# A change to a kernel

A Trainium2 kernel in raw Bass. Each change is traced through the code before it is run; then its result is given, and at the end why.

## The inputs

From the reference program:

~~~python
D_MODEL = 1024
BATCH = 1
SEQ = 512
DEPTH = 1
DEC_BATCH = 8
DEC_SEQ = 4
PAST_LEN = 2048
PAGE_SIZE = 128
HEAD_DIM = 64
ATTN_WIDTH = D_MODEL // 2
N_HEADS = ATTN_WIDTH // HEAD_DIM
CONV_WIDTH = D_MODEL - ATTN_WIDTH
CONV_K = 3
MIX_WIDTH = ATTN_WIDTH + CONV_WIDTH
IN_COLS = 3 * ATTN_WIDTH + 3 * CONV_WIDTH
BRANCHES = ((128, 1), (512, 4), (2048, 16))
W_MAX = 2048
Q_BLOCK = 128
ROPE_THETA = 10000.0
N_EXPERTS = 64
TOP_K = 8
N_GROUPS = 8
TOPK_GROUPS = 4
D_EXPERT = D_MODEL // 4
D_SHARED = D_EXPERT
ROUTED_SCALE = 2.5
MOE_BLOCK = 128
EPS = 1e-6
kernel_name = 'hymba_dilated_conv_moe_step'
_drawn_inputs = setup_inputs
def setup_inputs(seed: int = 0) -> dict:
    key = jax.random.key(seed)
    ks = jax.random.split(key, 24)
    def nrm(k, shape, scale):
        return jax.random.normal(k, shape, jnp.float32) * scale
    d = D_MODEL
    buf = min(W_MAX, PAST_LEN)
    return {
        'x_prompt': nrm(ks[0], (BATCH, SEQ, d), 1.0),
        'x_sample': nrm(ks[1], (DEC_BATCH, DEC_SEQ, d), 1.0),
        'c_prompt': nrm(ks[2], (BATCH, d), 1.0),
        'c_sample': nrm(ks[3], (DEC_BATCH, d), 1.0),
        'cache_k': nrm(ks[4], (DEPTH, DEC_BATCH, buf, N_HEADS, HEAD_DIM), 1.0),
        'cache_v': nrm(ks[5], (DEPTH, DEC_BATCH, buf, N_HEADS, HEAD_DIM), 1.0),
        'state_conv': nrm(ks[6], (DEPTH, DEC_BATCH, CONV_K - 1, CONV_WIDTH), 1.0),
        'w_ada': nrm(ks[7], (DEPTH, d, 6 * d), 0.5 * d ** -0.5),
        'b_ada': nrm(ks[8], (DEPTH, 6 * d), 0.02),
        'w_in': nrm(ks[9], (DEPTH, d, IN_COLS), d ** -0.5),
        'conv_w': nrm(ks[10], (DEPTH, CONV_K, CONV_WIDTH), CONV_K ** -0.5),
        'g_attn_out': 1.0 + nrm(ks[11], (DEPTH, ATTN_WIDTH), 0.02),
        'g_conv_out': 1.0 + nrm(ks[12], (DEPTH, CONV_WIDTH), 0.02),
        'w_out': nrm(ks[13], (DEPTH, MIX_WIDTH, d), MIX_WIDTH ** -0.5),
        'w_router': nrm(ks[14], (DEPTH, d, N_EXPERTS), d ** -0.5),
        'router_bias': nrm(ks[15], (DEPTH, N_EXPERTS), 0.01),
        'w_exp_gate': nrm(ks[16], (DEPTH, N_EXPERTS, d, D_EXPERT), d ** -0.5),
        'w_exp_up': nrm(ks[17], (DEPTH, N_EXPERTS, d, D_EXPERT), d ** -0.5),
        'w_exp_down': nrm(ks[18], (DEPTH, N_EXPERTS, D_EXPERT, d), D_EXPERT ** -0.5),
        'w_sh_gate': nrm(ks[19], (DEPTH, d, D_SHARED), d ** -0.5),
        'w_sh_up': nrm(ks[20], (DEPTH, d, D_SHARED), d ** -0.5),
        'w_sh_down': nrm(ks[21], (DEPTH, D_SHARED, d), D_SHARED ** -0.5),
        'g_final': 1.0 + nrm(ks[22], (d,), 0.02),
    }
def setup_inputs(seed=0):
    import zlib
    import numpy as np
    out = dict(_drawn_inputs(seed))
    spreads = {}
    factors = {'g_attn_out': 3.823, 'g_conv_out': 4.006, 'g_final': 2.812}
    for name, (base, spread) in spreads.items():
        noise = np.random.default_rng([zlib.crc32(name.encode()), seed]).standard_normal(out[name].shape)
        drawn = base * np.exp(spread * noise) if base else spread * noise
        out[name] = jnp.asarray(drawn.astype(out[name].dtype))
    for name, factor in factors.items():
        out[name] = (out[name] * factor).astype(out[name].dtype)
    return out
~~~

## The kernel

This version passes the check below. Parts that the changes do not touch are left out, as marked.

~~~python
import numpy as np
from contextlib import ExitStack
import concourse.bass as bass
from concourse import mybir
F32 = mybir.dt.float32
BF16 = mybir.dt.bfloat16
I32 = mybir.dt.int32
U32 = mybir.dt.uint32
ALU = mybir.AluOpType
ACT = mybir.ActivationFunctionType
AX = mybir.AxisListType
P = 128
# ... lines 13 to 15 left out
NS = DEC_B * DEC_T
NTOK = SEQ + NS
NPT = SEQ // P
NT = NPT + 1
HEADS, HD = 8, 64
W = HEADS * HD
# ... lines 22 to 47 left out
A_SEL = A_BD + W
A_END = A_SEL + 2 * NS
def rows(t):
    return P if t < NPT else NS
def branch_count(dist):
    n = np.zeros(dist.shape, np.float32)
    for w, d in BRANCHES:
        n += (dist >= 0) & (dist <= w) & (dist % d == 0)
    return n
def constants():
    p = np.arange(P)
    c = np.zeros((P, C_END), np.float32)
    c[:, C_ID:C_ID + P] = np.eye(P)
    c[:, C_IOTA:C_IOTA + P] = p[None]
    c[:, C_ROUND:C_ROUND + P] = LANE * (p[None] // 2)
    c[:, C_TRI:C_TRI + P] = p[:, None] < p[None]
    c[:, C_ONE:C_ONE + P] = 1
    g = np.arange(NGRP)
    c[:, C_LOW:C_LOW + 64] = (g[None] < g[:, None]).ravel()[None]
    for t in range(NT):
        c[:, C_VALID + t] = p < rows(t)
        c[:, C_LP + 5 * t + 0] = p
        c[:, C_LP + 5 * t + 1] = P * t - OUTSIDE
        c[:, C_LP + 5 * t + 3] = TOPK * p
        c[:, C_LP + 5 * t + 4] = TOPK * (P * t - OUTSIDE)
    c[:, C_POW] = -0.5
    c[:, C_FOLD:C_FOLD + NS] = p[:, None] % NS == np.arange(NS)[None]
    c[:, C_MOD] = p % QUEUES
    for n in range(2):
        c[:, C_DIV + n] = (p + n * P) // QUEUES
    c[:, C_TRIP:C_TRIP + TRIPS] = QUEUES * np.arange(TRIPS)[None]
    c[:, C_CQ:C_CQ + QUEUES] = LANE * np.arange(QUEUES)[None]
    a = np.zeros((P, A_END), np.float32)
    for n, diff in enumerate(range(NPT - 1, -1, -1)):
        m = branch_count(P * diff + p[:, None] - p[None])
        a[:, A_PM + n * P:A_PM + (n + 1) * P] = m
    a[:, A_PN:A_PN + 512] = np.where(a[:, A_PM:A_PM + 512] > 0, 0, -1e30)
    pos = np.concatenate([(WIN0 + 4 * p[None] + np.arange(4)[:, None]).ravel(),
                          (16 * np.arange(SPARSE)[None] + np.arange(4)[:, None]).ravel()])
    q = p % DEC_T
    for grp in range(2):
        m = np.zeros((P, SK), np.float32)
        m[:, :len(pos)] = branch_count(PAST + q[:, None] - pos[None])
        batch = 4 * grp + p // 32
        kb, kt = np.arange(NS) // DEC_T, np.arange(NS) % DEC_T
        m[:, len(pos):] = branch_count(q[:, None] - kt[None]) * (kb[None] == batch[:, None])
        a[:, A_SM + grp * SK:A_SM + (grp + 1) * SK] = m
        a[:, A_SN + grp * SK:A_SN + (grp + 1) * SK] = np.where(m > 0, 0, -1e30)
        a[:, A_SEL + grp * NS:A_SEL + (grp + 1) * NS] = (batch * DEC_T + q)[:, None] == np.arange(NS)[None]
    a[:, A_BD:A_BD + W] = (np.arange(W)[None] // HD) == ((p % 32) // DEC_T)[:, None]
    half = HD // 2
    inv = (10000.0 ** (-np.arange(half) / half)).astype(np.float32)
    where = np.zeros((NT, P), np.float32)
    where[:NPT] = np.arange(SEQ).reshape(NPT, P)
    where[NPT, :NS] = PAST + np.arange(NS) % DEC_T
    ang = (where[:, :, None] * inv[None, None]).astype(np.float32)
    cos, sin = np.cos(ang).astype(np.float32), np.sin(ang).astype(np.float32)
    r = np.concatenate([np.concatenate([cos, cos], -1), np.concatenate([-sin, sin], -1)], 0)
    r = np.ascontiguousarray(r.transpose(1, 0, 2).reshape(P, 2 * NT * HD))
    return c, a, r
def layer(nc, io):
    ctx = ExitStack()
    def sem(name):
        return ctx.enter_context(nc.semaphore(name))
    def keep(name, shape, dt=F32):
        return ctx.enter_context(nc.sbuf_tensor("sb_" + name, shape, dt))
    psum = ctx.enter_context(nc.psum_tensor("psum", [P, 8, 512], F32))
    mod_rows = nc.dram_tensor("mod_rows", (1 + DEC_B, 6 * D), F32, kind="Internal").ap()
    h_rows = nc.dram_tensor("h_rows", (NTOK, D), F32, kind="Internal").ap()
    expert_rows = nc.dram_tensor("expert_rows", (NTOK * TOPK, D), F32, kind="Internal").ap()
    cst = keep("cst", [P, C_END])
    stream = keep("stream", [P, 96 * 256])
    convg = keep("convg", [P, WC, NTOK])
    attn_sq = keep("attn_sq", [P, NT])
    conv_r = keep("conv_r", [P, NT])
    attn = keep("attn", [P, NT, W])
    gains = keep("gains", [P, 2, WC])
    ident = cst[:, C_ID:C_ID + P]
    stored = sem("stored")
    n_stores = [0]
# ... lines 128 to 133 stand in the diff
        return mod_rows[1:1 + DEC_B, j * D:(j + 1) * D].unsqueeze(1).broadcast_to([DEC_B, DEC_T, D])
    last_in = sem("last_in")
    def stage_1():
        st = ExitStack()
        def tmp(name, shape, dt=F32):
            return st.enter_context(nc.sbuf_tensor("sb_" + name, shape, dt))
        k_sb, v_sb = keeps["k"], keeps["v"]
        q_sb = attn
        xh = tmp("xh", [P, NT, D])
        hT = tmp("hT", [P, KC, NTOK])
        up = tmp("up", [P, WC, 2 + SEQ])
        us = tmp("us", [P, WC, DEC_B, 2 + DEC_T])
        rope = tmp("rope", [P, 2, NT, HD])
        rot = tmp("rot", [P, 2, W])
        mod = tmp("mod", [P, 3, W])
        modT = tmp("modT", [P, 2, KC, 1 + DEC_B])
        part = tmp("part", [P, W])
        side = tmp("side", [P, 2, W])
        product = tmp("product", [P, WC, NS])
        c_sb = hT[0:1 + DEC_B, :, :].rearrange("p k n -> p (k n)")[:, 0:D]
        cT = tmp("cT", [P, KC, 32])
        c_tmp = [rot[:, 0, n * 128:n * 128 + KC * 9] for n in range(3)]
        convw = tmp("convw", [P, 3, WC])
        state = side[0:2 * DEC_B, 0, :]
        tail_rows = side[0:2 + 2 * DEC_B, 1, :]
        ss = tmp("ss", [P, 2, NT])
        cs = tmp("cs", [P, NT])
        tail = tmp("tail", [P, WC, 2 + 2 * DEC_B])
        slots = stream[:, :].rearrange("p (s n) -> p s n", s=6)
        slab = slots[:, 0:3, :].rearrange("p s (k n) -> p s k n", k=2)
        ring = slots[:, 3:6, :].rearrange("p s (k n) -> p s k n", k=KC)
        flat = xh[:, :, :].rearrange("p t n -> p (t n)")
        hcT = flat[:, 0:WC * NTOK].rearrange("p (c n) -> p c n", c=WC)
        convT = flat[:, WC * NTOK:2 * WC * NTOK].rearrange("p (c n) -> p c n", c=WC)
        def by_batch(x):
            return x.rearrange("p c (b t) -> p c b t", b=DEC_B)
        slab_in = [sem(f"s1_slab{i}") for i in range(3)]
        w_in = [sem(f"s1_w{i}") for i in range(3)]
        slab_used = sem("s1_slab_used")
        cst_in, c_in, bias_in, x_in, small_in = (sem(f"s1_{n}") for n in
                                                 ("cst_in", "c_in", "bias_in", "x_in", "small_in"))
        c_exp, turned, cT_ok = (sem(f"s1_{n}") for n in ("c_exp", "turned", "cT_ok"))
        TURN_C, TURN_STATE, TURN_MOD, TURN_TAIL = 1, 2, 3, 4
        mod_ok, mod_out, mt_ok = (sem(f"s1_{n}") for n in ("mod_ok", "mod_out", "mt_ok"))
        h_ok, hT_ps, hT_a, hT_v = (sem(f"s1_{n}") for n in ("h_ok", "hT_ps", "hT_a", "hT_v"))
        part_ps, part_ok, merged, merge_read = (sem(f"s1_{n}") for n in
                                                ("part_ps", "part_ok", "merged", "merge_read"))
        proj, qk_ok, v_ok = (sem(f"s1_{n}") for n in ("proj", "qk_ok", "v_ok"))
        cmm, hc_ok, gcb_ok = (sem(f"s1_{n}") for n in ("cmm", "hc_ok", "gcb_ok"))
        st_ok, pads = (sem(f"s1_{n}") for n in ("st_ok", "pads"))
        sq_ok, ssq_ps, tail_ok, tail_sb = (sem(f"s1_{n}") for n in
                                           ("sq_ok", "ssq_ps", "tail_ok", "tail_sb"))
        ms_ok, cms_ok, rs_ok = (sem(f"s1_{n}") for n in ("ms_ok", "cms_ok", "rs_ok"))
        v_step = sem("s1_v_step")
        order = [3, 5, 4, 0, 1, 2]
        ada_bank = (1, 2, 7)
        with nc.Block() as block:
            @block.sync
            def _(sp):
                def load_slab(n):
                    if n >= 3:
                        sp.wait_ge(slab_used, n - 2)
                    s, u = n // 4, n % 4
                    src = io["w_ada"][0][2 * u * P:2 * (u + 1) * P, s * 4 * W:(s + 1) * 4 * W]
                    sp.dma_start(slab[:, n % 3], src.rearrange("(k p) n -> p k n", p=P)).then_inc(slab_in[n % 3], 16)
                def load_block(j):
                    if j >= 3:
                        sp.wait_ge(cmm, WC * (j - 2))
                    src = io["w_in"][0][:, order[j] * W:(order[j] + 1) * W]
                    sp.dma_start(ring[:, j % 3], src.rearrange("(k p) n -> p k n", p=P)).then_inc(w_in[j % 3], 16)
                sp.dma_start(c_sb[0:1, :], io["c_prompt"]).then_inc(c_in, 16)
                sp.dma_start(c_sb[1:, :], io["c_sample"]).then_inc(c_in, 16)
                sp.dma_start(cst[:, :], io["cst"]).then_inc(cst_in, 16)
                sp.dma_start(xh[:, 0:NPT, :], io["x_prompt"][0].rearrange("(t p) n -> p t n", p=P)).then_inc(x_in, 16)
                sp.dma_start(xh[0:NS, NPT, :], io["x_sample"].rearrange("b t n -> (b t) n")).then_inc(x_in, 16)
                for n in range(4):
                    load_slab(n)
                for j in range(3):
                    load_block(j)
                for n in range(4, 8):
                    load_slab(n)
                load_block(3)
                for n in range(8, 11):
                    load_slab(n)
# ... lines 218 to 232 stand in the diff
                pool.memset(cT[:, :, :], 0.0).then_inc(pads, 1)
                pool.memset(v_sb[:, NPT, :], 0.0).then_inc(pads, 1)
                pool.memset(up[:, :, 0:2], 0.0).then_inc(pads, 1)
                pool.dma_start(rope[:, :, :, :], io["rope"].rearrange("p (a t n) -> p a t n", a=2, t=NT)).then_inc(small_in, 16)
                pool.dma_start(state[:, :], io["state_conv"].rearrange("a b t n -> (a b t) n")).then_inc(small_in, 16)
                for j in range(3):
                    pool.dma_start(convw[:, j, :], io["conv_w"][0, j].rearrange("(c p) -> p c", p=P),
                                   allow_slow_non_contiguous=True).then_inc(small_in, 16)
                for j, g in enumerate(("g_attn_out", "g_conv_out")):
                    pool.dma_start(gains[:, j, :], io[g][0].rearrange("(c p) -> p c", p=P),
                                   allow_slow_non_contiguous=True).then_inc(small_in, 16)
                pool.wait_ge(cst_in, 16)
                for ready, dst, src in ((ms_ok, ss[:, 0], ss[:, 1]), (cms_ok, conv_r, cs)):
                    pool.wait_ge(ready, 1)
                    for r, a, b in ((P, 0, NPT), (NS, NPT, NT)):
                        pool.tensor_tensor(dst[0:r, a:b], src[0:r, a:b], cst[0:r, C_POW:C_POW + 1].broadcast_to([r, b - a]), ALU.pow).then_inc(rs_ok, 1)
                pool.wait_ge(rs_ok, 4)
            @block.scalar
            def _(act):
                act.wait_ge(pads, 1)
                bias = io["b_ada"].rearrange("a (s j n) -> a s j n", s=3, j=4)
                for j in range(4):
                    act.dma_start(mod[32 * j:32 * j + 1 + DEC_B, :, :],
                                  bias[:, :, j, :].broadcast_to([1 + DEC_B, 3, W])).then_inc(bias_in, 16)
                act.wait_ge(turned, TURN_C)
                act.activation(c_tmp[0], psum[:, 0, 0:KC * 9], ACT.Exp, scale=-1.0).then_inc(c_exp, 1)
                def normalize(t):
                    r = rows(t)
                    act.activation(xh[0:r, t, :], xh[0:r, t, :], ACT.Copy, scale=ss[0:r, 0, t:t + 1]).then_inc(h_ok, 1)
                def take_hT(t):
                    act.wait_ge(hT_ps, 2 * t + 1)
                    act.copy(hT[:, 0:4, t * P:t * P + rows(t)],
                             psum[:, 3 + (2 * t) % 4, :].rearrange("p (k n) -> p k n", k=4)[:, :, 0:rows(t)]).then_inc(hT_a, 1)
                act.wait_ge(x_in, 32)
                act.wait_ge(rs_ok, 2)
                normalize(0)
                for t in range(NT):
                    if t + 1 < NT:
                        normalize(t + 1)
                    take_hT(t)
                act.wait_ge(hT_a, NT)
                act.wait_ge(hT_v, NT)
                act.wait_ge(mt_ok, 1)
                for k in range(1, KC, 2):
                    act.activation(hT[:, k, 0:SEQ], hT[:, k, 0:SEQ], ACT.Identity, bias=modT[:, 0, k, 0:1],
                                   scale=modT[:, 1, k, 0:1]).then_inc(hT_a, 1)
                def take_part(j):
                    act.wait_ge(part_ps, j + 1)
                    if j:
                        act.wait_ge(merged, j)
                    act.copy(part[:, :], psum[:, 5, :]).then_inc(part_ok, 1)
                def take_hc(m):
                    act.wait_ge(cmm, m + 1)
                    act.copy(hcT[:, m, 0:SEQ], psum[:, 3 + m % 2, :]).then_inc(hc_ok, 1)
                def keep_mod(s):
                    act.wait_ge(mod_ok, s + 1)
                    for j in range(4):
                        n = 4 * s + j
                        act.dma_start(mod_rows[:, n * 512:(n + 1) * 512], mod[32 * j:32 * j + 1 + DEC_B, s, :]).then_inc(mod_out, 16)
                take_hc(0)
                take_part(0)
                take_hc(1)
                act.wait_ge(merged, 1)
                act.copy(hcT[:, :, SEQ:], psum[:, 6, 0:WC * NS].rearrange("p (c n) -> p c n", c=WC)).then_inc(merge_read, 1)
                take_hc(2)
                take_hc(3)
                take_part(1)
                keep_mod(1)
                take_part(2)
                act.wait_ge(small_in, 7 * 16)
                act.wait_ge(merge_read, 3)
                for m in range(WC):
                    act.wait_ge(gcb_ok, WC + m + 1)
                    act.activation(hcT[:, m, :], convT[:, m, :], ACT.Square).then_inc(sq_ok, 1)
                    act.activation(convg[:, m, :], convT[:, m, :], ACT.Copy, scale=gains[:, 1, m:m + 1]).then_inc(sq_ok, 1)
                keep_mod(2)
                take_part(3)
                take_part(4)
                act.wait_ge(pads, 3)
                def take_v(t):
                    act.wait_ge(proj, 2 * NPT + t + 1)
                    act.copy(v_sb[:, t, :], psum[:, (2 * NPT + t) % 3, :]).then_inc(v_ok, 1)
# ... lines 315 to 318 left out
                act.copy(v_sb[0:NS, NPT, :], psum[0:NS, 6, :]).then_inc(v_ok, 1)
# ... lines 320 to 323 left out
            def _(v):
# ... lines 325 to 403 left out
                v.wait_ge(merge_read, 1)
                step(v.tensor_tensor(us[:, :, :, 2:], merge, hcs, ALU.mult))
                settle()
                v.sem_inc(merge_read, 1)
# ... lines 408 to 426 left out
                v.tensor_tensor(cq, merge, cq, ALU.mult).then_inc(merge_read, 1)
# ... lines 428 to 430 left out
                def rotate(dst, src, t):
                    r = rows(t)
                    src = src.rearrange("p (h d) -> p h d", h=HEADS)
# ... lines 434 to 439 left out
                    step(v.tensor_tensor(ra, src, cos, ALU.mult))
                    step(v.tensor_tensor(rb[:, :, 0:h], src[:, :, h:], sin[:, :, 0:h], ALU.mult))
                    step(v.tensor_tensor(rb[:, :, h:], src[:, :, 0:h], sin[:, :, h:], ALU.mult))
# ... lines 443 to 445 left out
                for j, dst in ((0, q_sb), (1, k_sb)):
# ... lines 447 to 454 left out
                    for t in range(NPT):
# ... lines 456 to 458 left out
                        v.sem_inc(qk_ok, 1)
                        if t == 1:
                            v.wait_ge(merged, 4 + j)
                            rotate(dst, psum[0:NS, 6, :], NPT)
                            v.sem_inc(merge_read, 1)
            @block.tensor
            def _(pe):
# ... lines 466 to 492 left out
                def merge_turned(j):
                    pe.wait_ge(part_ok, j + 1)
                    if j:
                        pe.wait_ge(merge_read, j)
# ... lines 497 to 499 left out
                def merge_rows(j):
                    pe.wait_ge(part_ok, j + 1)
                    pe.wait_ge(merge_read, j)
# ... lines 503 to 554 left out
                for j in range(3):
# ... lines 556 to 570 left out
                    for t in range(NPT):
                        i = j * NPT + t
                        if i >= 3:
                            if i - 3 < 2 * NPT:
                                pe.wait_ge(qk_ok, i - 2)
                            else:
                                pe.wait_ge(v_ok, i - 2 - 2 * NPT)
                        for k in range(KC):
                            last = pe.matmul(psum[:, i % 3, :], hT[:, k, t * P:(t + 1) * P], ring[:, n % 3, k, :],
                                             start=(k == 0), stop=(k == KC - 1))
                        last.then_inc(proj, 1)
                        if t == 0:
                            sample_strips(n)
                        if t == 1:
                            merge_rows(n)
        st.close()
    wout_conv_in, wout_attn_in, shared_in = sem("wout_conv_in"), sem("wout_attn_in"), sem("shared_in")
    def gate_up_of(w):
        return w[:, 0:KC * 2 * FE].rearrange("p (a k n) -> p k a n", a=2, k=KC)
    def down_of(w):
        return w[:, KC * 2 * FE:].rearrange("p (k n) -> p k n", k=2)
    def load_gate_up(eng, dst, gate, up_, signal):
        for a, src in enumerate((gate, up_)):
            eng.dma_start(dst[:, a * KC * FE:(a + 1) * KC * FE],
                          src.rearrange("(p k) n -> p (k n)", p=P)).then_inc(signal, 16)
    def load_down(eng, dst, down, signal):
        eng.dma_start(dst[:, KC * 2 * FE:], down.rearrange("(p k) n -> p (k n)", p=P)).then_inc(signal, 16)
    def stage_2():
        st = ExitStack()
        def tmp(name, shape, dt=F32):
            return st.enter_context(nc.sbuf_tensor("sb_" + name, shape, dt))
        k_sb, v_sb = keeps["k"], keeps["v"]
        q_sb = attn
        masks = tmp("masks", [P, A_END])
        qT = tmp("qT", [P, WC, SEQ])
        kT = tmp("kT", [P, WC, SEQ])
        kTn = tmp("kTn", [P, WC, NS])
        qz = tmp("qz", [P, WC, DEC_B, HEADS * DEC_T])
        probs = tmp("probs", [P, 3, SEQ])
        pT = tmp("pT", [P, 2, SEQ])
        nmax = tmp("nmax", [P, NPT * HEADS])
        den = tmp("den", [P, NPT * HEADS])
        rden = tmp("rden", [P, NPT * HEADS])
        sp0 = tmp("s_probs", [P, SK])
        sp_of = (sp0[:, :], pT[:, :, :].rearrange("p a n -> p (a n)")[:, 0:SK])
        spT = tmp("s_pT", [P, 2, 9, P])
        snm = tmp("s_nm", [P, 2, 4])
        sden = tmp("s_den", [P, 2, 2])
        om = probs[:, 0:2, :]
        keyT = (qT, kT)
        UNITS = 2 * WC
        ring = stream[:, :].rearrange("p (s t n) -> p s t n", s=12, t=4)
        phases = [(kind, g, half) for kind in "kv" for g in range(2) for half in range(2)]
        wout = stream[:, 4 * 4096:6 * 4096].rearrange("p (k n) -> p k n", k=KC)
        masks_in = sem("s2_masks_in")
        row_in = [sem(f"s2_rows{i}") for i in range(3)]
        zeroed, turn_ps, turn_ok, new_ps, new_ok = (sem(f"s2_{n}") for n in
                                                    ("zeroed", "turn_ps", "turn_ok", "new_ps", "new_ok"))
        sc, sc_read, exp_ok, p_ok = (sem(f"s2_{n}") for n in ("sc", "sc_read", "exp_ok", "p_ok"))
        pT_ps, pT_ok, pv, pv_read = (sem(f"s2_{n}") for n in ("pT_ps", "pT_ok", "pv", "pv_read"))
        kt_ps, kt_a, kt_v, ssc = (sem(f"s2_{n}") for n in ("kt_ps", "kt_a", "kt_v", "ssc"))
        ssc_read, sexp, sp_ok = (sem(f"s2_{n}") for n in ("ssc_read", "sexp", "sp_ok"))
        spt_ps, spt_a, spt_v, spv, om_ok, fold = (sem(f"s2_{n}") for n in
                                                  ("spt_ps", "spt_a", "spt_v", "spv", "om_ok", "fold"))
        v_step = sem("s2_v_step")
        def arrived(eng, kind, g, half):
            j = phases.index((kind, g, half))
            eng.wait_ge(row_in[j % 3], 64 * (j // 3 + 1))
            return [ring[:, 4 * (j % 3) + b] for b in range(4)]
        def load_phase(eng, j):
            kind, g, half = phases[j]
            for b in range(4):
                c = io["cache_" + kind][0, 4 * g + b].rearrange("r h d -> r (h d)")
                dst = ring[:, 4 * (j % 3) + b]
                if half:
                    eng.dma_start(dst[0:SPARSE], c[0:WIN0, :].rearrange("(j s) n -> j s n", s=16)[:, 0:4, :]).then_inc(row_in[j % 3], 16)
                else:
                    eng.dma_start(dst, c[WIN0:, :].rearrange("(p t) n -> p t n", t=4)).then_inc(row_in[j % 3], 16)
        with nc.Block() as block:
            @block.sync
# ... lines 651 to 658 stand in the diff
                            sp.wait_ge(kt_ps, 4 * WC * (2 * g + half + 1))
                        else:
                            sp.wait_ge(spv, 2 * g + half + 1)
                    load_phase(sp, j)
                sp.wait_ge(spv, 2)
# ... lines 664 to 673 stand in the diff
                for i in range(2 * WC):
                    act.wait_ge(turn_ps, i + 1)
                    act.copy((qT, kT)[i % 2][:, i // 2, :], psum[:, 4 + i % 2, :]).then_inc(turn_ok, 1)
                N = NPT * HEADS
                for n in range(N + 2):
                    if n < N:
                        act.wait_ge(sc_read, n + 1)
                        w = (n // HEADS + 1) * P
                        act.activation(probs[:, n % 3, 0:w], probs[:, n % 3, 0:w], ACT.Exp,
                                       bias=nmax[:, n:n + 1], scale=-1.0).then_inc(exp_ok, 1)
                    m = n - 2
                    if m >= 0:
                        act.wait_ge(pT_ps, m + 1)
                        if m >= 2:
                            act.wait_ge(pv, m - 1)
                        w = (m // HEADS + 1) * P
                        act.copy(pT[:, m % 2, 0:w], psum[:, 4 + m % 2, 0:w]).then_inc(pT_ok, 1)
                def take_keys(e):
                    w = 4 * SPARSE if e // WC % 2 else WIN
                    if e >= 2:
                        act.wait_ge(ssc, e - 1)
                    for b in (0, 2):
                        act.wait_ge(kt_ps, 4 * e + b + 1)
                        act.copy(keyT[e % 2][:, b, 0:w], psum[:, b, 0:w]).then_inc(kt_a, 1)
                def exponent(g):
                    act.wait_ge(ssc_read, g + 1)
                    act.activation(sp_of[g], sp_of[g], ACT.Exp, bias=snm[:, g, 2:3], scale=-1.0).then_inc(sexp, 1)
                for e in range(2 * UNITS):
                    take_keys(e)
                    if e == UNITS + 1:
                        exponent(0)
                exponent(1)
                for g in range(2):
                    act.wait_ge(spt_ps, g + 1)
                    act.copy(spT[:, g, 0:4, :], psum[:, 3 * g, :].rearrange("p (t n) -> p t n", t=4)).then_inc(spt_a, 1)
            @block.vector
            def _(v):
                n_step = [0]
                def step(ins):
                    n_step[0] += 1
                    ins.then_inc(v_step, 1)
                def settle():
                    v.wait_ge(v_step, n_step[0])
                v.wait_ge(zeroed, 1)
                v.wait_ge(new_ps, 2)
                for h in range(HEADS):
                    lo = (h % 2) * HD
                    step(v.tensor_copy(qz[lo:lo + HD, h // 2, :, h * DEC_T:(h + 1) * DEC_T],
                                       psum[lo:lo + HD, 6, (h // 2) * NS:(h // 2 + 1) * NS].rearrange("p (b t) -> p b t", b=DEC_B)))
                step(v.tensor_copy(kTn[:, :, :], psum[:, 7, 0:WC * NS].rearrange("p (c n) -> p c n", c=WC)))
                settle()
                v.sem_inc(new_ok, 1)
                v.wait_ge(masks_in, 16)
                N = NPT * HEADS
                def finish_tile(i):
                    v.wait_ge(pv, HEADS * (i + 1))
                    step(v.reciprocal(rden[:, i * HEADS:(i + 1) * HEADS], den[:, i * HEADS:(i + 1) * HEADS]))
                    settle()
                    v.tensor_tensor(attn[:, i, :].rearrange("p (h d) -> p h d", h=HEADS),
                                    psum[:, 6 + i % 2, :].rearrange("p (h d) -> p h d", h=HEADS),
                                    rden[:, i * HEADS:(i + 1) * HEADS].unsqueeze(2).broadcast_to([P, HEADS, HD]),
                                    ALU.mult).then_inc(pv_read, 1)
                for n in range(N + 1):
                    if n < N:
                        i = n // HEADS
                        w, a = (i + 1) * P, (NPT - 1 - i) * P
                        v.wait_ge(sc, n + 1)
                        if n >= 3:
                            v.wait_ge(pT_ps, n - 2)
                        v.tensor_tensor_reduce(probs[:, n % 3, 0:w], psum[:, n % 3, 0:w], masks[:, A_PN + a:A_PN + 512],
                                               -HD ** -0.5, 3e38, ALU.add, ALU.min, nmax[:, n:n + 1]).then_inc(sc_read, 1)
                    if n >= 1:
                        m = n - 1
                        i = m // HEADS
                        w, a = (i + 1) * P, (NPT - 1 - i) * P
                        v.wait_ge(exp_ok, m + 1)
                        v.tensor_tensor_reduce(probs[:, m % 3, 0:w], probs[:, m % 3, 0:w], masks[:, A_PM + a:A_PM + 512],
                                               1.0, 0.0, ALU.mult, ALU.add, den[:, m:m + 1]).then_inc(p_ok, 1)
                    if n % HEADS == 5 and n > HEADS:
                        v.wait_ge(p_ok, n)
# ... lines 754 to 787 left out
                v.wait_ge(zeroed, 2)
# ... lines 789 to 806 left out
            def _(pe):
                for j, src in enumerate((q_sb, k_sb)):
                    for c in range(WC):
                        last = pe.transpose(psum[:, 6 + j, c * NS:(c + 1) * NS], src[0:NS, NPT, c * P:(c + 1) * P],
                                            ident[0:NS, 0:NS])
                    last.then_inc(new_ps, 1)
                for i in range(2 * WC):
                    if i >= 2:
                        pe.wait_ge(turn_ok, i - 1)
                    for t in range(NPT):
                        last = pe.transpose(psum[:, 4 + i % 2, t * P:(t + 1) * P],
                                            (q_sb, k_sb)[i % 2][:, t, (i // 2) * P:(i // 2 + 1) * P], ident)
# ... lines 819 to 821 left out
                for n in range(N + 3):
# ... lines 823 to 838 left out
                    if m >= 0:
# ... lines 840 to 845 left out
                        for t in range(i + 1):
                            last = pe.matmul(psum[:, 6 + i % 2, h * HD:(h + 1) * HD], pT[:, m % 2, t * P:(t + 1) * P],
                                             v_sb[:, t, h * HD:(h + 1) * HD], start=(t == 0), stop=(t == i))
# ... lines 849 to 889 left out
                def values(g):
                    pe.wait_ge(spt_a, g + 1)
                    pe.wait_ge(spt_v, 2 * (g + 1))
                    for half in range(2):
                        rows_ = arrived(pe, "v", g, half)
                        for t in range(4 * half, 4 * half + 4 + half):
                            k = SPARSE if 4 <= t < 8 else P
                            for b in range(4):
                                lo = 32 * b
                                rhs = rows_[b][0:k, t % 4, :] if t < 8 else v_sb[:, NPT, :]
# ... lines 900 to 917 left out
    def stage_3():
# ... lines 919 to 970 left out
        names = ("x_in bc_in small_in ams rs an_ok aT_ps aT_ok prod_c prod_a tc_ok x2_ok ms h2_ok h2_ps h2_sb logit "
                 "ex_ok zeroed mask_ok cnt_ps blk_ok tab_ps tab_ok table_ok consts_ok "
# ... lines 973 to 985 left out
        def trips(eng):
            eng.wait_ge(s["tab_ok"], 1)
            return eng.value_load(n_trips, min_val=0, max_val=TRIPS)
        def expert_of(eng, b, j):
            return eng.value_load(experts[:, bass.ds(LANES * b + j, 1)], min_val=0, max_val=NE - 1)
# ... lines 991 to 1073 left out
        with nc.Block() as block:
            @block.sync
            def _(sp):
                sp.dma_start(x2[:, 0:NPT, :], io["x_prompt"][0].rearrange("(t p) n -> p t n", p=P)).then_inc(s["x_in"], 16)
                sp.dma_start(x2[0:NS, NPT, :], io["x_sample"].rearrange("b t n -> (b t) n")).then_inc(s["x_in"], 16)
# ... lines 1079 to 1081 left out
                sp.dma_start(wr[:, :, :], io["w_router"][0].rearrange("(p k) n -> p k n", p=P)).then_inc(s["small_in"], 16)
                sp.dma_start(bias[:, :], bc_row(io["router_bias"], P)).then_inc(s["small_in"], 16)
                load_gate_up(sp, shared_w, io["w_sh_gate"][0], io["w_sh_up"][0], shared_in)
                load_down(sp, shared_w, io["w_sh_down"][0], shared_in)
# ... lines 1086 to 1088 left out
                def weights_of(name, e):
                    return io[name][0, bass.ds(e, 1)].rearrange("a d f -> (a d) f")
# ... lines 1091 to 1126 left out
            def _(pool):
                minus_half = cst[:, C_POW:C_POW + 1]
                def inverse_root(dst, src):
                    n = dst.shape[1]
                    pool.tensor_tensor(dst, src, minus_half[0:dst.shape[0]].broadcast_to([dst.shape[0], n]), ALU.pow).then_inc(s["rs"], 1)
# ... lines 1132 to 1134 left out
                pool.memset(table[:, :, :, :].rearrange("p t e c -> p (t e c)"), 0.0).then_inc(s["zeroed"], 1)
                pool.wait_ge(s["zeroed"], 1)
# ... lines 1137 to 1144 left out
                pool.memset(cf[:, 0:1152], 0.0).then_inc(s["zeroed"], 1)
                pool.memset(scores, 1.0).then_inc(s["zeroed"], 1)
                for n in range(2):
                    pool.wait_ge(h_out[n], 16 * (3 - n))
                pool.memset(xg[:, :, :], 0.0).then_inc(s["zeroed"], 1)
                last_row, last_expert_row = pool.to_reg(NTOK - 1), pool.to_reg(NTOK * TOPK - 1)
                pool.wait_ge(s["zeroed"], 4)
# ... lines 1152 to 1173 left out
            def _(act):
# ... lines 1175 to 1207 left out
                act.wait_ge(s["zeroed"], 3)
# ... lines 1209 to 1239 left out
                act.dma_start(gfin, bc_row(io["g_final"].unsqueeze(0), P)).then_inc(last_in, 16)
# ... lines 1241 to 1586 left out
    def stage_4(x2, ysh, gate2, gfin, ss, work):
# ... lines 1588 to 1596 left out
        with nc.Block() as block:
            @block.sync
            def _(sp):
# ... lines 1600 to 1606 left out
                sp.wait_ge(stored, 16 * n_stores[0])
# ... lines 1608 to 1622 left out
            def _(act):
                for j, t in enumerate(order):
                    act.wait_ge(y_ok, j + 1)
                    dst = (io["y_prompt"][0, t * P:(t + 1) * P, :] if t < NPT else
                           io["y_sample"].rearrange("b t n -> (b t) n"))
# ... lines 1628 to 1675 left out
    keeps = {n: kv.enter_context(nc.sbuf_tensor("sb_" + n, [P, NT, W], F32)) for n in "kv"}
# ... lines 1677 to 1684 left out
_OUTS = {'y_prompt': (1, SEQ, D), 'y_sample': (DEC_B, DEC_T, D),
# ... lines 1686 to 1688 left out
def build(nc, shapes):
    io = {n: nc.dram_tensor(n, s, F32, kind="ExternalInput").ap() for n, s in shapes.items()}
    io |= {n: nc.dram_tensor(n, s, F32, kind="ExternalOutput").ap() for n, s in _OUTS.items()}
    layer(nc, io)
# ... lines 1693 to 1702 left out
~~~

## The check

Each version is built for the chip and then run in the instruction-level simulator with its race detector on. The run must end, and the outputs must be finite and agree with the reference within bounds. A version can fail by a data race, a semaphore race, a deadlock, NaN or inf, wrong values, a read of memory that it has not written, or a refusal by the build. The simulator fills memory that was never written with NaN and refuses most reads of bytes that still belong to an earlier tile.

## Change 1, to the kernel above

~~~diff
--- before.py
+++ after.py
@@ -128,6 +128,9 @@
     def store(eng, dst, src):
         n_stores[0] += 1
         return eng.dma_start(dst, src).then_inc(stored, 16)
+    def store_rows(eng, name, src):
+        store(eng, io[name + "_prompt"].rearrange("a b (t p) h d -> p (a b t) (h d)", p=P), src[:, 0:NPT, :])
+        store(eng, io[name + "_sample"].rearrange("a b t h d -> (a b t) (h d)"), src[0:NS, NPT, :])
     def bc_row(ap_row, n):
         return ap_row.broadcast_to([n, ap_row.shape[1]])
     def mod_sample(j):
@@ -218,15 +221,12 @@
                 load_block(4)
                 load_slab(11)
                 load_block(5)
-                sp.wait_ge(qk_ok, 2 * NPT)
-                sp.wait_ge(v_ok, NT)
-                sp.wait_ge(merge_read, 5)
-                for name, src in (("k", k_sb), ("v", v_sb)):
-                    store(sp, io[name + "_prompt"].rearrange("a b (t p) h d -> p (a b t) (h d)", p=P), src[:, 0:NPT, :])
-                    store(sp, io[name + "_sample"].rearrange("a b t h d -> (a b t) (h d)"), src[0:NS, NPT, :])
                 sp.wait_ge(tail_sb, 1)
                 store(sp, io["conv_prompt"].rearrange("a b t n -> (a b t) n"), tail_rows[0:2, :])
                 store(sp, io["conv_sample"].rearrange("a b t n -> (a b t) n"), tail_rows[2:, :])
+                sp.wait_ge(qk_ok, 2 * NPT)
+                sp.wait_ge(merge_read, 5)
+                store_rows(sp, "k", k_sb)
             @block.gpsimd
             def _(pool):
                 pool.memset(mod[:, :, :], 0.0).then_inc(pads, 1)
@@ -651,8 +651,9 @@
             def _(sp):
                 sp.dma_start(masks[:, :], io["masks"]).then_inc(masks_in, 16)
                 for j in range(len(phases)):
-                    if j == 2:
-                        sp.wait_ge(stored, 6 * 16)
+                    if j == 3:
+                        sp.wait_ge(zeroed, 2)
+                        store_rows(sp, "v", v_sb)
                     if j >= 3:
                         kind, g, half = phases[j - 3]
                         if kind == "k":
@@ -664,10 +665,11 @@
                 w_out = io["w_out"][0].rearrange("(k p) n -> p k n", p=P)
                 sp.dma_start(wout[:, WC:, :], w_out[:, WC:, :]).then_inc(wout_conv_in, 16)
                 sp.dma_start(wout[:, 0:WC, :], w_out[:, 0:WC, :]).then_inc(wout_attn_in, 16)
+                sp.wait_ge(stored, 6 * 16)
             @block.gpsimd
             def _(pool):
                 pool.memset(qz[:, :, :, :], 0.0).then_inc(zeroed, 1)
-                pool.wait_ge(stored, 6 * 16)
+                pool.wait_ge(stored, 4 * 16)
                 pool.memset(spT[:, :, 8, :], 0.0).then_inc(zeroed, 1)
             @block.scalar
             def _(act):
~~~

### Trace

1. Hunks in order.
 - Hunk 1 adds `store_rows`, which issues two stores (prompt rows, sample rows), each adding 16 to `stored`.
 - Hunk 2 (stage 1, SP): the `tail_rows` stores now come first. Then come waits on `qk_ok` and `merge_read` and the k stores. The `v_ok` wait and the v stores leave the stage.
 - Hunk 3 (stage 2, SP): `stored` >= 96 at `j == 2` is removed. At `j == 3` SP waits `zeroed` >= 2 and issues the v stores.
 - Hunk 4: SP ends stage 2 with `stored` >= 96, and Pool waits for 64 instead of 96 before `pool.memset(spT[:, :, 8, :], 0.0)`.

2. `store_rows` is called twice with two stores each, and the tail has two, so `n_stores` reaches 6 as before. The helper changes no shape or operand.

3. Stage 1, SP. Does the early `sp.wait_ge(tail_sb, 1)` block anything? Every slab and block load stands before it, so no producer needs a later SP instruction. For k, prompt rotations bring `qk_ok` to 8 (q 4, k 4). `merge_read` gets 1 from ACT, 2 from the `us` product, 3 from `cq`, then 4 (q) and 5 (k) after the sample rotations. Value 5 therefore follows the k sample rows. The k data are complete at the store.

4. The v stores lost `sp.wait_ge(v_ok, NT)`. They now sit in stage 2's Block. Stage 2's PE reads `q_sb` and `k_sb` from its first instruction with no semaphore, so the kernel relies on the Block boundary to order compute. ACT's last `v_sb` copy lies before that boundary. `v_sb` is only read in the printed stage 2 lines, so the stores meet no writer there.

5. Can `stored` >= 64 be met by the wrong increments? Before `zeroed` reaches 2, only tail (2) and k (2) are issued, totalling exactly 64. The v stores wait for `zeroed` 2, which Pool raises only after that wait. So 64 means all four landed, and 96 means all six. SP's chain `stored` -> Pool -> `zeroed` -> SP has no return edge, so there is no cycle. The end wait on 96 keeps the v reads inside stage 2.

6. What did the removed `j == 2` wait cover? Stage 1's temporaries and stage 2's share space. Counted as bytes per partition from the same base: xh 20480, hT 17408 (37888), up 8224 (46112), us 768 (46880), rope 2560 (49440), rot 4096 (53536), mod 6144 (59680), modT 576 (60256), part 2048 (62304), side 4096 (66400). `tail_rows` is `side`'s second half, 64352 to 66400, partitions 0 to 17.

7. Stage 2, with SK = 512 + 384 + 32 = 928 and A_END = 1024 + 4*928 + 512 + 64 = 5312: masks 21248, qT 29440, kT 37632, kTn 38144, qz 42240, probs 48384, pT 52480, nmax/den/rden 52864, s_probs 56576, spT 65792, snm 65824, sden 65840. The constant lines are left out; these sizes follow from the printed shapes. So `tail_rows` lies under the last part of `spT` for g = 1, and under `snm` and `sden`.

8. `spT` slot 8 is written after Pool's 64, which includes the tail stores. The ACT copies into `spT[:, g, 0:4, :]` end at 61184 + 2048 = 63232, below 64352. Vector waits `zeroed` 2 at one printed place. That part is covered.

9. What orders `snm` for g = 0 after the tail stores? ACT reads `bias=snm[:, g, 2:3]` in `exponent(0)`, called at `e == UNITS + 1` = 9, after `ssc_read` >= 1. ACT then does `take_keys(10)`. Units 8 to 11 use phase 2 and units 12 to 15 use phase 3. Keys of unit 12 need the banks freed by ACT's later copies, so `snm` for g = 0 must be written before any phase 3 key can be used.

10. Before the change, phase 2 was issued after `stored` 96. If Vector takes unit 8's keys before that maximum, as ACT's call at e = 9 suggests, the `snm` write followed the stores. After the change, phase 2 is issued with no wait on `stored`; only phase 3 follows `zeroed` 2. By step 9 phase 3 comes too late. The remaining cover would be a Vector wait on `zeroed` 2 before the write. The one printed stands after lines 754 to 787, next to the `spT` work. The lines writing `snm` are left out, so its exact place is unseen.

11. Could DMA order close it? Phases 0 to 2 follow the tail stores on the SP queue. The Trainium skill's DMA page says that within one queue of one SDMA engine a later completion implies that an earlier descriptor has finished reading, but that a kernel author's ordering is the completion semaphore. The stores spread over 2 and 16 engines and the loads over 16 (both 128 and 96 divide by 16), so silicon may well have read the tail rows by then. No semaphore states it, however, and a detector of semaphore order would report a tail-store read against Vector's write.

12. The remaining pieces hold: `wout` loads use stream bytes after `spv` 2, and the final `stored` count is unchanged. One serious suspect is the write-after-read on bytes 65792 to 65824, between the conv state stores and `snm`. It rests on unseen Vector lines and on how queue order is credited. Deadlock and wrong counts are closed by steps 3 and 5. The forecast is a data race, with a pass quite possible.

Verdict before the run: it fails with a data race (chance of passing: 42 in 100).

### Result

The version passed the check. It also gave the right result on a Trainium2 chip.

## Why change 1 passed

A near version failed with a semaphore race:

~~~text
SemaphoreRace: SP (I-988) increments semaphore 100:stored from 64 to 80 and is not ordered after Pool (I-1023)'s wait for it >= 64, which can be met by SP (I-88) (incremented it to 16), SP (I-89) (incremented it to 32), SP (I-92) (incremented it to 48), SP (I-93) (incremented it to 64) and also by SP (I-89) (incremented it to 32), SP (I-92) (incremented it to 48), SP (I-93) (incremented it to 64) and this update: on hardware the wait may pass after either.
~~~

From that version to this one:

~~~diff
--- before.py
+++ after.py
@@ -653,4 +653,5 @@
                 for j in range(len(phases)):
                     if j == 3:
+                        sp.wait_ge(zeroed, 2)
                         store_rows(sp, "v", v_sb)
                     if j >= 3:
~~~

The riskiest point is one semaphore, `stored`, counting six stores while Pool's `pool.wait_ge(stored, 4 * 16)` needs four particular ones: the two `tail_rows` stores and the two k stores. Only `sp.wait_ge(zeroed, 2)` before `store_rows(sp, "v", v_sb)` makes 64 mean those four. `zeroed` reaches 2 only when the memset behind Pool's wait completes, so no v increment can exist earlier. The final `sp.wait_ge(stored, 6 * 16)` then covers all six.

The near version lacks only that line. Its message has SP I-988 raising `stored` from 64 to 80, likely the first v store. It says Pool I-1023's wait for 64 can be met by I-88, I-89, I-92 and I-93, or by I-89, I-92, I-93 and this update. I-88, likely the `tail_rows[0:2, :]` store, is not in the second set, so the wait would not by itself prove I-88 complete when Pool clears `spT[:, :, 8, :]`. By the trace's layout, the g = 1 part of that slot, bytes 65280 to 65792, lies inside `tail_rows`.

The deciding rule behind the message is this: an increment that is not among those a wait counts on, and could stand in for one of them, must be ordered after that wait or after the increments that the wait counts. The Trainium skill's DMA page agrees: DMAs in flight that share a semaphore can fill each other's count.

The trace in hindsight. Step 11 failed. It argued from "Phases 0 to 2" and concluded "No semaphore states it", overlooking the `masks` load, which SP also issues after the tail stores. That load spans 128 partitions, so it uses 16 engines, and Vector passes `v.wait_ge(masks_in, 16)` before the attention loop and the sample statistics. The DMA page says that within one queue of one engine, when a later descriptor completes, an earlier one has finished reading. The tail stores' reads therefore precede Vector's `snm` write. The page's advice to wait on the first DMA's semaphore concerns a reader of written data. Which edge the detector credited is not shown; the pass shows that it reported no race here.

Step 10 made the same omission when it called a Vector wait on `zeroed` 2 "The remaining cover": the wait on `masks_in` was already there, and step 12 carried the omission into the forecast. Its account of the old protection was only conditional: group 0's maximum needs units 0 to 7, phases 0 and 1, and whether Vector took unit 8's keys first stands in lines that are left out. The passing version does not have the suspected race. Step 5 correctly closed the real risk.

To carry over. When stores that share one completion semaphore are moved past a partial-count wait, check that later increments are ordered after that wait or after the increments that it counts. Before calling reused bytes unprotected, check what an already awaited later DMA on the same queue and engines proves about earlier reads.
